# A change to a kernel

A Trainium2 kernel in Tile. Each change is traced through the code before it is run; then its result is given, and at the end why.

## The inputs

From the reference program:

~~~python
D_MODEL = 2048
BATCH = 1
SEQ = 256
DEPTH = 1
ATTN_WIDTH = D_MODEL // 2
CONV_WIDTH = D_MODEL - ATTN_WIDTH
HEAD_DIM = 128
N_HEADS = ATTN_WIDTH // HEAD_DIM
IN_COLS = 3 * ATTN_WIDTH + 2 * CONV_WIDTH
BLOCK = 256
TOP_BLOCKS = 3
Q_CHUNK = 16
CONV_K = 31
N_BUCKETS = 32
MAX_DISTANCE = 128
N_GROUPS = 4
EXPERTS_PER_GROUP = 8
N_EXPERTS = N_GROUPS * EXPERTS_PER_GROUP
EXPERT_TOP_K = 2
D_EXPERT = 256
PLE_DIM = 256
ALPHA = (2 * DEPTH) ** 0.25
BETA = (8 * DEPTH) ** -0.25
LN_EPS = 1e-5
kernel_name = "hymba_moba_conformer_hmoe_deepnorm"
_drawn_inputs = setup_inputs
def setup_inputs(seed: int = 0) -> dict:
    key = jax.random.key(seed)
    ks = jax.random.split(key, 24)
    f32 = jnp.float32
    nrm = lambda k, shape, s: jax.random.normal(k, shape, f32) * s
    return {
        "x": nrm(ks[0], (BATCH, SEQ, D_MODEL), 1.0),
        "p": nrm(ks[1], (DEPTH, BATCH, SEQ, PLE_DIM), 1.0),
        "w_in": nrm(ks[2], (DEPTH, D_MODEL, IN_COLS), D_MODEL ** -0.5),
        "conv_w": nrm(ks[3], (DEPTH, CONV_K, CONV_WIDTH), CONV_K ** -0.5),
        "conv_b": nrm(ks[4], (DEPTH, CONV_WIDTH), 0.02),
        "conv_ln_g": 1.0 + nrm(ks[5], (DEPTH, CONV_WIDTH), 0.02),
        "conv_ln_b": nrm(ks[6], (DEPTH, CONV_WIDTH), 0.02),
        "w_out": nrm(ks[7], (DEPTH, ATTN_WIDTH + CONV_WIDTH, D_MODEL), BETA * D_MODEL ** -0.5),
        "rel_bias": nrm(ks[8], (N_BUCKETS, N_HEADS), 0.5),
        "ln1_g": 1.0 + nrm(ks[9], (DEPTH, D_MODEL), 0.02),
        "ln1_b": nrm(ks[10], (DEPTH, D_MODEL), 0.02),
        "router_g_w": nrm(ks[11], (DEPTH, D_MODEL, N_GROUPS), D_MODEL ** -0.5),
        "router_g_b": nrm(ks[12], (DEPTH, N_GROUPS), 0.01),
        "router_e_w": nrm(ks[13], (DEPTH, D_MODEL, N_EXPERTS), D_MODEL ** -0.5),
        "router_e_b": nrm(ks[14], (DEPTH, N_EXPERTS), 0.01),
        "expert_w_gu": nrm(ks[15], (DEPTH, N_EXPERTS, D_MODEL, 2 * D_EXPERT), D_MODEL ** -0.5),
        "expert_w_down": nrm(ks[16], (DEPTH, N_EXPERTS, D_EXPERT, D_MODEL), BETA * D_EXPERT ** -0.5),
        "ln2_g": 1.0 + nrm(ks[17], (DEPTH, D_MODEL), 0.02),
        "ln2_b": nrm(ks[18], (DEPTH, D_MODEL), 0.02),
        "ple_w": nrm(ks[19], (DEPTH, PLE_DIM, D_MODEL), 0.5 * PLE_DIM ** -0.5),
        "ple_gate_w": nrm(ks[20], (DEPTH, D_MODEL, D_MODEL), D_MODEL ** -0.5),
    }
def setup_inputs(seed=0):
    import zlib
    import numpy as np
    out = dict(_drawn_inputs(seed))
    spreads = {}
    factors = {'conv_b': 3.532,
     'conv_ln_g': 6.003,
     'conv_ln_b': 5.896,
     'router_g_b': 6.491,
     'router_e_b': 5.383,
     'ln2_g': 2.909,
     'ln2_b': 2.928}
    for name, (base, spread) in spreads.items():
        noise = np.random.default_rng([zlib.crc32(name.encode()), seed]).standard_normal(out[name].shape)
        drawn = base * np.exp(spread * noise) if base else spread * noise
        out[name] = __import__('jax').numpy.asarray(drawn.astype(out[name].dtype))
    for name, factor in factors.items():
        out[name] = (out[name] * factor).astype(out[name].dtype)
    return out
~~~

## The kernel

This version passes the check below. Parts that the changes do not touch are left out, as marked.

~~~python
# ... lines 1 to 4 stand in the diff
from concourse import mybir
from concourse._compat import with_exitstack
F32 = mybir.dt.float32
F32R = mybir.dt.float32r
I32 = mybir.dt.int32
AF = mybir.ActivationFunctionType
ALU = mybir.AluOpType
AX = mybir.AxisListType
SP = mybir.EngineType.SP
P = 128
T = 256
NT = 2
D = 2048
KT = D // P
# ... lines 19 to 21 left out
NE = 32
EPG = 8
NG = 4
CH = 512
NCH = D // CH
NB = 32
EPS = 1e-5
# ... lines 29 to 43 stand in the diff
    me = NB // 2
    nf = np.maximum(n, me).astype(np.float32)
    large = me + (np.log(nf / np.float32(me)) / np.log(128 / me) * (NB - me)).astype(np.int32)
    large = np.minimum(large, NB - 1)
    return np.where(n < me, n, large)
def _constants():
    cols, where = [], {}
# ... lines 51 to 56 left out
    put("ident", np.eye(P))
    put("ones", np.ones((P, P)))
    put("tri", (p[:, None] < p[None, :]).astype(np.float32))
    put("st64", (p[:, None] % 64 == np.arange(64)[None]).astype(np.float32))
    put("st32", (p[:, None] % 32 == np.arange(32)[None]).astype(np.float32))
    put("iota", np.tile(np.arange(P), (P, 1)))
    put("descg", np.tile(NG - np.arange(NG), (P, 1)))
    put("desce", np.tile(NE - np.arange(NE), (P, 1)))
    e = np.arange(NE)
    st = np.isin(e, STATIC)
    kmul = np.where(st, 0, NE)
    kadd = np.where(st, -1 - e, NE - 1 - e)
    put("kmul", np.tile(kmul, (P, 1)))
    put("kadd", np.tile(kadd, (P, 1)))
# ... lines 71 to 77 left out
    oh = np.zeros((NB + 1, 384), np.float32)
    oh[_t5_bucket(dist), i] = (dist >= 0)
    oh[NB] = dist < 0
# ... lines 81 to 84 left out
_SMALLS = (("convw", CT * CONV_K), ("convb", CT), ("clng", CT), ("clnb", CT), ("relb", NH),
           ("rw", KT * 36), ("rb", 36), ("g1c", KT), ("b1c", KT), ("pT", 2 * T))
_SW, _o = {}, 0
for _n, _s in _SMALLS:
    _SW[_n] = (_o, _s)
    _o += _s
_SN = _o
_SE = _SW["rw"][0]
_RN = _SW["pT"][0] - _SE
@with_exitstack
def tile_trunk(ctx, tc, xT, x, smalls, consts, win_m, win_v, wout, lnrows,
               gu, dn, plew, wgate, out):
    nc = tc.nc
    PE, ACT, DVE, POOL = nc.tensor, nc.scalar, nc.vector, nc.gpsimd
    @contextmanager
    def later(off):
        p = tc.cur_priority
# ... lines 102 to 107 stand in the diff
    dram = ctx.enter_context(tc.tile_pool(name="dram", bufs=1, space=bass.MemoryType.DRAM))
    wsp = ctx.enter_context(tc.tile_pool(name="ws", bufs=WSB))
    rp = ctx.enter_context(tc.tile_pool(name="rp", bufs=1, side="right"))
    NC1 = _CE
    cst = base.tile([P, NC1], F32, name="cst")
    z = [base.tile([P, D], F32, name=f"z{t}") for t in range(NT)]
    epsc = base.tile([P, 1], F32, name="epsc")
    DVE.memset(epsc, EPS)
    stM, stA, stB = ExitStack(), ExitStack(), ExitStack()
    mp = stM.enter_context(tc.tile_pool(name="mp", bufs=1, side="right"))
    ap = stA.enter_context(tc.tile_pool(name="ap", bufs=1))
    cst2 = ap.tile([P, _CONST.shape[1] - NC1], F32, name="cst2")
    sml = ap.tile([P, _SE], F32, name="sml")
    def C(name):
        o, n = _CW[name]
        return cst[:, o:o + n] if o < NC1 else cst2[:, o - NC1:o - NC1 + n]
# ... lines 124 to 126 left out
    def pst(shape, name, tag):
        return ps.tile(shape, F32, tag=tag, bufs={"g": 4, "d": 2, "x": 2}[tag], name=name)
    def load(src, name):
        t = ringp.tile([P, D], F32, tag="ring", name=name)
        nc.sync.dma_start(t, src)
        return t
    def split(src, h, l):
        ACT.copy(h, src)
        DVE.tensor_tensor(l, src, h.bitcast(F32), op=ALU.subtract)
    def wsplit(src, name):
        h = wsp.tile([P, CH], F32R, tag="wh", name=f"{name}h")
        l = wsp.tile([P, CH], F32R, tag="wl", name=f"{name}l")
        split(src, h, l)
        return h, l
    def mm3(o, lh, ll, rh, rl, start, stop):
        PE.matmul(o, lh, rh, start=start, stop=False)
        PE.matmul(o, lh, rl, start=False, stop=False)
        PE.matmul(o, ll, rh, start=False, stop=stop)
    def rstd_of(var, r, tmp):
        ACT.activation(r, var, AF.Sqrt, bias=epsc, scale=1.0)
        DVE.reciprocal(r, r)
        DVE.tensor_scalar(tmp, var, EPS, None, op0=ALU.add)
        DVE.tensor_tensor(tmp, tmp, r, op=ALU.mult)
        DVE.tensor_tensor(tmp, tmp, r, op=ALU.mult)
        DVE.tensor_scalar(tmp, tmp, -0.5, 1.5, op0=ALU.mult, op1=ALU.add)
        DVE.tensor_tensor(r, r, tmp, op=ALU.mult)
# ... lines 153 to 230 left out
    def conv_norm():
# ... lines 232 to 244 left out
        for c in range(CT):
            DVE.tensor_tensor(yall[:, c], yall[:, c], crs, op=ALU.mult)
            cs = ap.tile([P, T], F32, tag="sg", bufs=2, name=f"cs{c}")
# ... lines 248 to 250 left out
    for h in range(NH):
# ... lines 252 to 259 left out
        qT = ap.tile([P, T], F32, tag="qT", bufs=2, name=f"qT{h}")
        kT = ap.tile([P, T], F32, tag="kT", bufs=2, name=f"kT{h}")
        ACT.copy(qT, pq)
        ACT.copy(kT, pk)
        s = pst([P, CH], f"s{h}", "x")
        PE.matmul(s[:, 0:P], qT[:, 0:P], kT[:, 0:P], start=True, stop=True)
        PE.matmul(s[:, P:P + T], qT[:, P:T], kT, start=True, stop=True)
        pr = ap.tile([P, 3 * P], F32, tag="pr", bufs=2, name=f"pr{h}")
        DVE.scalar_tensor_tensor(pr[:, 0:P], s[:, 0:P], SCALE, biasn[:, h, P:T], op0=ALU.mult, op1=ALU.add)
        DVE.scalar_tensor_tensor(pr[:, P:], s[:, P:P + T], SCALE, biasn[:, h], op0=ALU.mult, op1=ALU.add)
        nm = ap.tile([P, 2], F32, tag="nm", bufs=2, name=f"nm{h}")
        DVE.tensor_reduce(nm[:, 0:1], pr[:, 0:P], axis=AX.X, op=ALU.max, negate=True)
        DVE.tensor_reduce(nm[:, 1:2], pr[:, P:], axis=AX.X, op=ALU.max, negate=True)
# ... lines 273 to 279 stand in the diff
        tp = pst([P, CH], f"tp{h}", "x")
        for i in range(3):
            PE.transpose(tp[:, i * P:(i + 1) * P], pr[:, i * P:(i + 1) * P], C("ident"))
        pt = ap.tile([P, 3 * P], F32, tag="pt", bufs=2, name=f"pt{h}")
        ACT.copy(pt, tp[:, :3 * P])
        av = pst([P, CH], f"av{h}", "d")[:, :T]
        hs = slice(h * P, (h + 1) * P)
        PE.matmul(av, v[0][:, hs], pt[:, 0:T], start=True, stop=False)
# ... lines 288 to 293 stand in the diff
        o, n = _SW[name]
        return rw[:, o - _SE:o - _SE + n]
    lng = bp.tile([P, D], F32, name="lng")
    lnb = bp.tile([P, D], F32, name="lnb")
    st1 = [bp.tile([P, NCH, 6], F32, name=f"st1{t}") for t in range(NT)]
    def stats(zt, st, c):
        DVE.bn_stats(st[:, c], zt[:, c * CH:(c + 1) * CH])
    def router_setup():
# ... lines 302 to 307 stand in the diff
        DVE.tensor_tensor(gW, rw3, R_("g1c").unsqueeze(2).to_broadcast([P, KT, 36]), op=ALU.mult)
        DVE.tensor_tensor(bW, rw3, R_("b1c").unsqueeze(2).to_broadcast([P, KT, 36]), op=ALU.mult)
        gbs = bp.tile([P, 2, 36], F32, name="gbs")
        DVE.tensor_reduce(gbs[:, 0], gW.rearrange("p k n -> p n k"), axis=AX.X, op=ALU.add)
        DVE.tensor_reduce(gbs[:, 1], bW.rearrange("p k n -> p n k"), axis=AX.X, op=ALU.add)
        gbp = pst([P, 2, 36], "gbp", "x")
        PE.matmul(gbp[:, 0], C("ones"), gbs[:, 0], start=True, stop=True)
        PE.matmul(gbp[:, 1], C("ones"), gbs[:, 1], start=True, stop=False)
        PE.matmul(gbp[:, 1], C("ones")[0:1], R_("rb")[0:1], start=False, stop=True)
        gb = bp.tile([P, 2, 36], F32, name="gb")
        ACT.copy(gb, gbp)
        return gW, gb
    lgp = pst([P, CH], "lgp", "g")[:, :T]
    for c in range(NCH):
        o = [pst([P, CH], f"po{c}{t}", "g") for t in range(NT)]
        for gi, g in enumerate((2, 3, 0, 1)):
            w = load(wout[c, g], f"wo{c}{g}")
            for k in range(4):
                kt = g * 4 + k
                wh, wl = wsplit(w[:, k * CH:(k + 1) * CH], f"wso{c}{kt}")
                for t in range(NT):
                    ts_ = slice(t * P, (t + 1) * P)
                    mm3(o[t], mixh[kt][:, ts_], mixl[kt][:, ts_], wh, wl,
                        gi == 0 and k == 0, gi == 3 and k == 3)
        if c == 0:
            gW, gb = router_setup()
        zT = bp.tile([P, 4, T], F32, tag="zT", bufs=2, name=f"zT{c}")
        for t in range(NT):
            cs = slice(c * CH, (c + 1) * CH)
            DVE.scalar_tensor_tensor(z[t][:, cs], z[t][:, cs], ALPHA, o[t], op0=ALU.mult, op1=ALU.add)
            stats(z[t], st1[t], c)
            tp = pst([P, 4, P], f"zp{t}{c}", "x")
            for k in range(4):
                kt = c * 4 + k
                PE.transpose(tp[:, k], z[t][:, kt * P:(kt + 1) * P], C("ident"))
            ACT.copy(zT[:, :, t * P:(t + 1) * P], tp)
        for k in range(4):
            kt = c * 4 + k
# ... lines 346 to 515 stand in the diff
            gs = [gu[i, g] for g in range(4)]
            ds_ = [dn[i, k] for k in range(2)]
        else:
            e = nc.values_load(order[0:1, i:i + 1], engines=[SP], min_val=0, max_val=NE - 1,
                               skip_runtime_bounds_check_because="an expert's index from a permutation")
            gs = [gu[bass.ds(e, 1), g].rearrange("o p f -> (o p) f") for g in range(4)]
            ds_ = [dn[bass.ds(e, 1), k].rearrange("o p f -> (o p) f") for k in range(2)]
        return f"{kind[0]}{i}", gs, ds_
    def activate(nat, w, name):
        at = rp.tile([P, T], F32, tag="at", bufs=2, name=f"at{name}")
# ... lines 526 to 578 stand in the diff
                    poss[:, t, r0:r0 + G].unsqueeze(2).to_broadcast([P, G, M]), op=ALU.is_equal)
                if G > 1:
                    DVE.tensor_copy(S[:, t, b, P:W], S[:, t, b, :W - P].bitcast(F32))
                DVE.tensor_tensor(
                    Sw[:, t].rearrange("p (g m) -> p g m", g=G),
                    S[:, t, b, :P].bitcast(F32).rearrange("p (g m) -> p g m", g=G),
                    combs[:, t, r0:r0 + G].unsqueeze(2).to_broadcast([P, G, M]), op=ALU.mult)
# ... lines 586 to 595 stand in the diff
                kt = q * 2 + k
                i = 0
                for t in range(NT):
                    for hx in (hh, hl):
                        PE.matmul(xp[:, k].rearrange("p (b s) -> p b s", b=2),
# ... lines 601 to 614 stand in the diff
        st = {128: None, 64: "st64", 32: "st32"}[M]
        srcs = [sources(("rank", r0 + e)) for e in range(G)]
        folds = []
        for e in range(G):
            _, gs, _ = srcs[e]
            s0 = b * P + e * M
            pg = pst([P, CH], f"pg{name}{e}", "g")
            for g in range(4):
                gp = load(gs[g], f"gu{name}{e}{g}")
                for k in range(4):
                    kt = g * 4 + k
                    j = kt % G
                    PE.matmul(pg[j * M:(j + 1) * M], XT[kt // 2][:, kt % 2, s0:s0 + M],
                              gp[:, k * CH:(k + 1) * CH],
                              start=kt < G, stop=kt >= KT - G, tile_position=(0, j * M) if G > 1 else None)
# ... lines 630 to 641 left out
        at = activate(nat, w, name)
        tp = pst([P, 2, P], f"atp{name}", "x")
# ... lines 644 to 660 left out
        for e in range(G):
            _, _, ds_ = srcs[e]
            dp = [load(ds_[k], f"dn{name}{e}{k}") for k in range(2)]
            for q in range(4 // G):
# ... lines 665 to 671 left out
                for n in range(q * G, (q + 1) * G):
                    j = (n + e) % G
                    js = slice(j * M, (j + 1) * M)
                    split(dps[js], Yh[n][js], Yl[n][js])
            yield
            yield
        for n in range(NCH):
            for t in range(NT):
                o = pst([P, CH], f"so{name}{n}{t}", "x")
                ts_ = slice(t * P, (t + 1) * P)
                sct = tabs[n % G]
                PE.matmul(o, sct[:, ts_], Yh[n], start=True, stop=False)
                PE.matmul(o, sct[:, ts_], Yl[n], start=False, stop=True)
                zs = z[t][:, n * CH:(n + 1) * CH]
                DVE.tensor_tensor(zs, zs, o, op=ALU.add)
                if done:
                    done(t, n)
    st2 = [rp.tile([P, NCH, 6], F32, name=f"st2{t}") for t in range(NT)]
# ... lines 690 to 697 stand in the diff
            if i + 1 < len(PAIRS):
# ... lines 699 to 707 stand in the diff
                next(s0)
                m += 1
                for _ in range((n + 1) * 6 // 16 - n * 6 // 16):
                    next(s1)
                    m += 1
                if m >= DENSE_EVERY:
                    m -= DENSE_EVERY
                    next(sd, None)
            for _ in s1:
                pass
            for _ in s0:
                m += 1
                if m >= DENSE_EVERY:
                    m -= DENSE_EVERY
                    next(sd, None)
        else:
            n = 0
            for st_ in (s0, s1):
                for _ in st_:
                    n += 1
                    if n % 4 == 2:
                        next(sd, None)
        for _ in sd:
# ... lines 731 to 758 stand in the diff
                for t in range(NT):
                    ts_ = slice(t * P, (t + 1) * P)
                    mm3(o[t], h2h[:, kt, ts_], h2l[:, kt, ts_], wh, wl, kt == 0, kt == KT - 1)
        for t in range(NT):
            sg = dp_.tile([P, CH], F32, tag="osg", bufs=4, name=f"osg{c}{t}")
            ACT.activation(sg, o[t], AF.Sigmoid)
            DVE.tensor_tensor(sg, sg, ple[t][:, cs], op=ALU.mult)
            DVE.tensor_tensor(sg, sg, z[t][:, cs], op=ALU.add)
            nc.sync.dma_start(out[t * P:(t + 1) * P, cs], sg)
def _layout(i):
# ... lines 769 to 775 left out
    sm = np.zeros((P, _SN), np.float32)
# ... lines 777 to 817 left out
~~~

## The check

Each version is built for the chip and then run in the instruction-level simulator with its race detector on. The run must end, and the outputs must be finite and agree with the reference within bounds. A version can fail by a data race, a semaphore race, a deadlock, NaN or inf, wrong values, a read of memory that it has not written, or a refusal by the build. The simulator fills memory that was never written with NaN and refuses most reads of bytes that still belong to an earlier tile. Tile gives a tile its slot at its first write; tiles of one tag take their slots in the order in which the code first writes them, while other ready work may be reordered; a deadlock over slots is found when the kernel is built.

## Change 1, to the kernel above

~~~diff
--- before.py
+++ after.py
@@ -1,4 +1,5 @@
 from contextlib import ExitStack, contextmanager, nullcontext
+from itertools import chain
 import numpy as np
 import concourse.bass as bass
 import concourse.tile as tile
@@ -29,15 +30,15 @@
 ALPHA = 2.0 ** 0.25
 SCALE = P ** -0.5
 RING = 6
-STATIC = ()
-PAIRS = (((16, 32), (4, 128), 0), ((8, 64), (10, 64), 1), ((20, 32), (5, 128), 2),
-         ((12, 64), (14, 64), None), ((24, 32), (6, 128), 3), ((28, 32), (7, 128), None))
+STATIC = (0,)
+PAIRS = (((15, 32), (3, 128), 0), ((7, 64), (9, 64), 1), ((19, 32), (4, 128), 2),
+         ((11, 64), (13, 64), None), ((23, 32), (5, 128), None), ((27, 32), (6, 128), None))
+AFF_LATE = 0
 CONV_LATE = 600
 CNORM_AT, CNORM_LATE = 2, 300
 DENSE_EVERY = 4
 GATHER_LATE = 0
 EXP_AT = 4
-PLE_LATE = 0
 WSB = 3
 def _t5_bucket(n):
     n = np.maximum(n, 0)
@@ -102,6 +103,21 @@
         tc.cur_priority = p + off
         yield
         tc.cur_priority = p
+    @contextmanager
+    def in_order():
+        traced = nc.cur_bb.bb.instructions
+        mark = traced[-1]
+        yield
+        start = next(k for k in reversed(range(len(traced))) if traced[k] is mark) + 1
+        prev = {}
+        for i in traced[start:]:
+            if i.engine in (PE.engine, ACT.engine, DVE.engine):
+                if i.engine in prev:
+                    tc.add_manual_dep(
+                        i, prev[i.engine].name,
+                        mybir.DependencyInfo(mybir.DependencyClass.NoSync, mybir.DependencyReason.DATA),
+                        reason="in_order")
+                prev[i.engine] = i
     base = ctx.enter_context(tc.tile_pool(name="base", bufs=1))
     ringp = ctx.enter_context(tc.tile_pool(name="ring", bufs=RING))
     ps = ctx.enter_context(tc.tile_pool(name="ps", bufs=1, space=bass.MemoryType.PSUM))
@@ -273,7 +289,7 @@
         sm = ap.tile([P, 2], F32, tag="sm", bufs=2, name=f"sm{h}")
         with tc.issue_after(last_silu.ins) if h >= EXP_AT else nullcontext():
             ACT.activation(pr[:, 0:P], pr[:, 0:P], AF.Exp, bias=nm[:, 0:1], accum_out=sm[:, 0:1])
-            ACT.activation(pr[:, P:], pr[:, P:], AF.Exp, bias=nm[:, 1:2], accum_out=sm[:, 1:2])
+            last_exp = ACT.activation(pr[:, P:], pr[:, P:], AF.Exp, bias=nm[:, 1:2], accum_out=sm[:, 1:2])
         DVE.reciprocal(sm, sm)
         DVE.tensor_scalar(pr[:, 0:P], pr[:, 0:P], sm[:, 0:1], None, op0=ALU.mult)
         DVE.tensor_scalar(pr[:, P:], pr[:, P:], sm[:, 1:2], None, op0=ALU.mult)
@@ -288,6 +304,10 @@
         PE.matmul(av[:, P:], v[1][:, hs], pt[:, T:], start=False, stop=True)
         split(av, mixh[h], mixl[h])
     stA.close()
+    dum = rp.tile([P, 1], F32, name="dum")
+    with tc.issue_after(last_exp.ins):
+        ACT.activation(dum, epsc, AF.Sqrt)
+    sp = ctx.enter_context(tc.tile_pool(name="sp", bufs=1))
     bp = stB.enter_context(tc.tile_pool(name="bp", bufs=1))
     rw = bp.tile([P, _RN], F32, name="rw")
     def R_(name):
@@ -302,6 +322,8 @@
         nc.sync.dma_start(rw, smalls[:, _SE:_SE + _RN])
         nc.sync.dma_start(lng, lnrows[0:1].to_broadcast([P, D]))
         nc.sync.dma_start(lnb, lnrows[1:2].to_broadcast([P, D]))
+        ACT.mul(lng, lng, ALPHA)
+        ACT.mul(lnb, lnb, ALPHA)
         rw3 = R_("rw").rearrange("p (k n) -> p k n", k=KT)
         gW = bp.tile([P, KT, 36], F32, name="gW")
         bW = bp.tile([P, KT, 36], F32, name="bW")
@@ -346,170 +368,63 @@
             PE.matmul(lgp[:36], gW[:, kt], zT[:, k], start=kt == 0, stop=kt == KT - 1)
     stM.close()
     hp = ctx.enter_context(tc.tile_pool(name="hp", bufs=1, side="right"))
-    def norm_stats(st, pool, name):
-        mv = pool.tile([P, 2], F32, name=f"mv{name}")
-        DVE.bn_aggr(mv, st)
-        r = pool.tile([P, 1], F32, name=f"r{name}")
-        tmp = pool.tile([P, 1], F32, name=f"rt{name}")
-        rstd_of(mv[:, 1:2], r, tmp)
-        return mv, r
+    def norm_stats(sts, pool, name):
+        mv = pool.tile([P, NT, 2], F32, name=f"mv{name}")
+        for t in range(NT):
+            DVE.bn_aggr(mv[:, t], sts[t])
+        r = pool.tile([P, NT], F32, name=f"r{name}")
+        tmp = pool.tile([P, NT], F32, name=f"rt{name}")
+        rstd_of(mv[:, :, 1], r, tmp)
+        nmr = pool.tile([P, NT], F32, name=f"nmr{name}")
+        DVE.scalar_tensor_tensor(nmr, mv[:, :, 0], -1.0, r, op0=ALU.mult, op1=ALU.mult)
+        return [(mv[:, t, 0:1], r[:, t:t + 1], nmr[:, t:t + 1]) for t in range(NT)]
     def transposed(zt, t, c, Th, Tl, name):
         tp = pst([P, 4, P], f"tr{name}{t}{c}", "x")
         for k in range(4):
             kt = c * 4 + k
             PE.transpose(tp[:, k], zt[:, kt * P:(kt + 1) * P], C("ident"))
         split(tp, Th[:, c * 4:c * 4 + 4, t * P:(t + 1) * P], Tl[:, c * 4:c * 4 + 4, t * P:(t + 1) * P])
-    mvr = [norm_stats(st1[t], bp, f"n1{t}") for t in range(NT)]
     hTh = hp.tile([P, KT, T], F32R, name="hTh")
     hTl = hp.tile([P, KT, T], F32R, name="hTl")
-    hh = [hp.tile([P, D], F32R, name=f"hh{t}") for t in range(NT)]
-    hl = [hp.tile([P, D], F32R, name=f"hl{t}") for t in range(NT)]
+    stH = ExitStack()
+    hhp = stH.enter_context(tc.tile_pool(name="hhp", bufs=1, side="right"))
+    hh = [hhp.tile([P, D], F32R, name=f"hh{t}") for t in range(NT)]
+    hl = [hhp.tile([P, D], F32R, name=f"hl{t}") for t in range(NT)]
     gbc = rp.tile([P, 2, KT], F32, name="gbc")
     DVE.tensor_copy(gbc[:, 0], R_("g1c"))
     DVE.tensor_copy(gbc[:, 1], R_("b1c"))
     def first_norm(c):
         cs = slice(c * CH, (c + 1) * CH)
         for t in range(NT):
-            mv, r = mvr[t]
-            DVE.tensor_scalar(z[t][:, cs], z[t][:, cs], mv[:, 0:1], r, op0=ALU.subtract, op1=ALU.mult)
-            split(z[t][:, cs], hh[t][:, cs], hl[t][:, cs])
+            ACT.activation(z[t][:, cs], z[t][:, cs], AF.Identity, bias=mvr[t][2], scale=mvr[t][1])
+    def turn(c):
+        return [pst([P, 2, T], f"trh{c}{j}", "x") for j in range(2)]
+    def turn_one(tp, c, j):
+        for k in range(2):
+            kt = c * 4 + j * 2 + k
+            for t in range(NT):
+                PE.transpose(tp[j][:, k, t * P:(t + 1) * P], z[t][:, kt * P:(kt + 1) * P], C("ident"))
+    def affine_one(tp, tmp, c, j, k, eng):
+        kt = c * 4 + j * 2 + k
+        g_, b_ = gbc[:, 0, kt:kt + 1], gbc[:, 1, kt:kt + 1]
+        if eng is DVE:
+            DVE.tensor_scalar(tmp[:, j * 2 + k], tp[j][:, k], g_, b_, op0=ALU.mult, op1=ALU.add)
+        else:
+            ACT.activation(tmp[:, j * 2 + k], tp[j][:, k], AF.Identity, bias=b_, scale=g_)
+    def first_split(c, t, eng=None):
+        cs = slice(c * CH, (c + 1) * CH)
+        if eng is DVE:
+            DVE.tensor_copy(hh[t][:, cs], z[t][:, cs])
+        else:
+            ACT.copy(hh[t][:, cs], z[t][:, cs])
+        DVE.tensor_tensor(hl[t][:, cs], z[t][:, cs], hh[t][:, cs].bitcast(F32), op=ALU.subtract)
     def first_affine(c):
         cs = slice(c * CH, (c + 1) * CH)
         for t in range(NT):
             DVE.tensor_tensor(z[t][:, cs], z[t][:, cs], lng[:, cs], op=ALU.mult)
             DVE.tensor_tensor(z[t][:, cs], z[t][:, cs], lnb[:, cs], op=ALU.add)
-            transposed(z[t], t, c, hTh, hTl, "h")
-            ACT.mul(z[t][:, cs], z[t][:, cs], ALPHA)
-    def behind(ins):
-        return tc.issue_after(ins.ins)
-    lgT = bp.tile([36, T], F32, name="lgT")
-    ACT.copy(lgT, lgp[:36])
-    lps = pst([P, NT, 36], "lps", "d")
-    for t in range(NT):
-        PE.transpose(lps[:, t], lgT[:, t * P:(t + 1) * P], C("ident")[:36, :36])
-    lg = bp.tile([P, NT, 36], F32, name="lg")
-    nmu = bp.tile([P, NT], F32, name="nmu")
-    for t in range(NT):
-        mv, r = mvr[t]
-        DVE.tensor_scalar(nmu[:, t:t + 1], mv[:, 0:1], -1.0, None, op0=ALU.mult)
-        DVE.scalar_tensor_tensor(lg[:, t], gb[:, 0], nmu[:, t:t + 1], lps[:, t], op0=ALU.mult, op1=ALU.add)
-        DVE.scalar_tensor_tensor(lg[:, t], lg[:, t], r, gb[:, 1], op0=ALU.mult, op1=ALU.add)
-    G_ = lg[:, :, 0:NG]
-    E_ = lg[:, :, NG:]
-    def rt(name, n, pool=None):
-        return (pool or bp).tile([P, NT, n], F32, name=name)
-    def bc(a, n):
-        return a.to_broadcast([P, NT, n])
-    def cb(name, n):
-        return C(name).unsqueeze(1).to_broadcast([P, NT, n])
-    def first_max(src, desc, n, name):
-        m = rt(f"{name}m", 1)
-        DVE.tensor_reduce(m, src, axis=AX.X, op=ALU.max)
-        q = rt(f"{name}q", n)
-        DVE.tensor_tensor(q, src, bc(m, n), op=ALU.is_equal)
-        DVE.tensor_tensor(q, q, cb(desc, n), op=ALU.mult)
-        mq = rt(f"{name}mq", 1)
-        DVE.tensor_reduce(mq, q, axis=AX.X, op=ALU.max)
-        oh = rt(f"{name}oh", n)
-        DVE.tensor_tensor(oh, q, bc(mq, n), op=ALU.is_equal)
-        return m, oh
-    gm, goh = first_max(G_, "descg", NG, "g")
-    gd = rt("gd", NG)
-    DVE.tensor_tensor(gd, G_, bc(gm, NG), op=ALU.subtract)
-    ACT.activation(gd, gd, AF.Exp)
-    pg_ = rt("pg_", 1)
-    DVE.tensor_reduce(pg_, gd, axis=AX.X, op=ALU.add)
-    gmask = rt("gmask", NG)
-    DVE.tensor_scalar(gmask, goh, -1.0, 1e30, op0=ALU.add, op1=ALU.mult)
-    el = rt("el", NE)
-    for t in range(NT):
-        DVE.tensor_tensor(el[:, t].rearrange("p (g e) -> p g e", g=NG),
-                          E_[:, t].rearrange("p (g e) -> p g e", g=NG),
-                          gmask[:, t].unsqueeze(2).to_broadcast([P, NG, EPG]), op=ALU.add)
-    m1, oh1 = first_max(el, "desce", NE, "e")
-    el2 = rt("el2", NE)
-    DVE.tensor_scalar(el2, oh1, -2e30, None, op0=ALU.mult)
-    DVE.tensor_tensor(el2, el2, el, op=ALU.add)
-    m2, oh2 = first_max(el2, "desce", NE, "f")
-    rr = rt("rr", 1)
-    DVE.tensor_tensor(rr, m2, m1, op=ALU.subtract)
-    ACT.activation(rr, rr, AF.Exp)
-    den = rt("den", 1)
-    DVE.tensor_scalar(den, rr, 1.0, None, op0=ALU.add)
-    DVE.tensor_tensor(den, den, pg_, op=ALU.mult)
-    c1 = rt("c1", 1)
-    DVE.reciprocal(c1, den)
-    c2 = rt("c2", 1)
-    DVE.tensor_tensor(c2, c1, rr, op=ALU.mult)
-    Aas = rt("Aas", NE)
-    aas = DVE.tensor_tensor(Aas, oh1, oh2, op=ALU.add)
-    comb = rt("comb", NE, rp)
-    cmb2 = rt("cmb2", NE)
-    DVE.tensor_tensor(comb, oh1, bc(c1, NE), op=ALU.mult)
-    DVE.tensor_tensor(cmb2, oh2, bc(c2, NE), op=ALU.mult)
-    DVE.tensor_tensor(comb, comb, cmb2, op=ALU.add)
-    cnt = pst([P, CH], "cnt", "d")
-    PE.matmul(cnt[:, 0:NE], C("ones"), Aas[:, 0], start=True, stop=False)
-    PE.matmul(cnt[:, 0:NE], C("ones"), Aas[:, 1], start=False, stop=True)
-    PE.matmul(cnt[:NE, 64:65], Aas[:, 0], C("ones")[:, 0:1], start=True, stop=False)
-    PE.matmul(cnt[:NE, 64:65], Aas[:, 1], C("ones")[:, 0:1], start=False, stop=True)
-    pos = pst([P, NT, NE], "pos", "d")
-    PE.matmul(pos[:, 0], C("tri"), Aas[:, 0], start=True, stop=True)
-    PE.matmul(pos[:, 1], C("ones"), Aas[:, 0], start=True, stop=False)
-    PE.matmul(pos[:, 1], C("tri"), Aas[:, 1], start=False, stop=True)
-    krow = bp.tile([NE, NE], F32, name="krow")
-    DVE.tensor_tensor(krow, cnt[:NE, 0:NE], C("kmul")[:NE], op=ALU.mult)
-    DVE.tensor_tensor(krow, krow, C("kadd")[:NE], op=ALU.add)
-    kcol = bp.tile([NE, 1], F32, name="kcol")
-    DVE.tensor_scalar(kcol, cnt[:NE, 64:65], C("kmulc")[:NE], C("kaddc")[:NE], op0=ALU.mult, op1=ALU.add)
-    kgt = bp.tile([NE, NE], F32, name="kgt")
-    DVE.tensor_scalar(kgt, krow, kcol, None, op0=ALU.is_gt)
-    rank = bp.tile([NE, 1], F32, name="rank")
-    DVE.tensor_reduce(rank, kgt, axis=AX.X, op=ALU.add)
-    perm = bp.tile([NE, NE], F32, name="perm")
-    DVE.tensor_scalar(perm, C("iota")[:NE, :NE], rank, None, op0=ALU.is_equal)
-    ordp = pst([P, CH], "ordp", "d")
-    PE.matmul(ordp[0:1, 0:NE], C("ecol")[:NE], perm, start=True, stop=True)
     order = rp.tile([1, NE], I32, name="order")
-    odi = DVE.tensor_copy(order, ordp[0:1, 0:NE])
-    pm = rt("pm", NE)
-    DVE.tensor_scalar(pm, pos, 1.0, None, op0=ALU.add)
-    DVE.tensor_tensor(pm, pm, Aas, op=ALU.mult)
-    DVE.tensor_scalar(pm, pm, -1.0, None, op0=ALU.add)
-    tps = pst([P, CH], "tps", "d")
-    for t in range(NT):
-        PE.transpose(tps[:NE, t * P:(t + 1) * P], pm[:, t], C("ident"))
-        PE.transpose(tps[:NE, T + t * P:T + (t + 1) * P], comb[:, t], C("ident"))
-    tsb = bp.tile([NE, 2 * T], F32, name="tsb")
-    ACT.copy(tsb, tps[:NE])
-    srt = pst([P, 2, NT, NE], "srt", "d")
-    for i in range(2):
-        for t in range(NT):
-            PE.matmul(srt[:, i, t], tsb[:, i * T + t * P:i * T + (t + 1) * P], perm, start=True, stop=True)
-    sc = rp.tile([P, 2, NT, NE], F32, name="sc")
-    DVE.tensor_copy(sc, srt)
-    poss = sc[:, 0]
-    combs = sc[:, 1]
-    with behind(aas):
-        first_norm(0)
-    with behind(odi):
-        for c in range(1, NCH):
-            first_norm(c)
-    pT = bp.tile([P, 2, T], F32, name="pT")
-    o_ = _SW["pT"][0]
-    pdr = dram.tile([NT, P, D], F32, name="pdr")
-    with later(PLE_LATE):
-        pw = [load(plew[k], f"pw{k}") for k in range(2)]
-        nc.sync.dma_start(pT, smalls[:, o_:o_ + 2 * T].rearrange("p (k t) -> p k t", k=2))
-        for t in range(NT):
-            for c in range(NCH):
-                cs = slice(c * CH, (c + 1) * CH)
-                pl = pst([P, CH], f"pl{c}{t}", "g")
-                for k in range(2):
-                    PE.matmul(pl, pT[:, k, t * P:(t + 1) * P], pw[k][:, cs], start=k == 0, stop=k == 1)
-                ple = bp.tile([P, CH], F32, tag="ple", bufs=3, name=f"ple{t}{c}")
-                ACT.copy(ple, pl)
-                nc.gpsimd.dma_start(pdr[t, :, cs], ple)
+    comb = rp.tile([P, NT, NE], F32, name="comb")
     def sources(src):
         kind, i = src
         if kind == "static":
@@ -526,53 +441,200 @@
         ACT.activation(at, nat[:, :T], AF.Silu)
         DVE.scalar_tensor_tensor(at, at, w, nat[:, T:], op0=ALU.mult, op1=ALU.mult)
         return at
-    def dense(src, cw_):
-        name, gs, ds_ = sources(src)
-        F = [pst([P, CH], f"F{name}_{t}", "g") for t in range(NT)]
-        for g in range(4):
-            gp = load(gs[g], f"gu{name}{g}")
-            for k in range(4):
-                kt = g * 4 + k
-                wh, wl = wsplit(gp[:, k * CH:(k + 1) * CH], f"wsg{name}{kt}")
+    class Dense:
+        def __init__(self, src, cw_):
+            self.cw_ = cw_
+            self.name, self.gs, self.ds_ = sources(src)
+            self.gp, self.ws = {}, {}
+            self.at = 0
+        def fetch(self, g):
+            self.gp[g] = load(self.gs[g], f"gu{self.name}{g}")
+        def fetch_down(self):
+            self.dp = [load(self.ds_[k], f"dn{self.name}{k}") for k in range(2)]
+        def prep(self, kt):
+            if kt // 4 not in self.gp:
+                self.fetch(kt // 4)
+            k = kt % 4
+            self.ws[kt] = wsplit(self.gp[kt // 4][:, k * CH:(k + 1) * CH], f"wsg{self.name}{kt}")
+        def mm(self, kt):
+            if kt == 0:
+                self.F = [pst([P, CH], f"F{self.name}_{t}", "g") for t in range(NT)]
+            wh, wl = self.ws.pop(kt)
+            for t in range(NT):
+                ts_ = slice(t * P, (t + 1) * P)
+                mm3(self.F[t], hTh[:, kt, ts_], hTl[:, kt, ts_], wh, wl, kt == 0, kt == KT - 1)
+            self.at = kt + 1
+        def steps(self):
+            while self.at < KT:
+                kt = self.at
+                if kt not in self.ws:
+                    self.prep(kt)
+                self.mm(kt)
+                if self.at % 4 == 0:
+                    yield
+            yield from self.down()
+        def down(self):
+            name = self.name
+            ah = rp.tile([P, 2, T], F32R, tag="dah", name=f"dah{name}")
+            al = rp.tile([P, 2, T], F32R, tag="dal", name=f"dal{name}")
+            for t in range(NT):
+                at = activate(self.F[t], self.cw_(t), f"{name}{t}")
+                tp = pst([P, 2, P], f"dtp{name}{t}", "x")
+                for k in range(2):
+                    PE.transpose(tp[:, k], at[:, k * P:(k + 1) * P], C("ident"))
+                split(tp, ah[:, :, t * P:(t + 1) * P], al[:, :, t * P:(t + 1) * P])
+            if not hasattr(self, "dp"):
+                self.fetch_down()
+            dp = self.dp
+            for n in range(NCH):
+                cs = slice(n * CH, (n + 1) * CH)
+                o = [pst([P, CH], f"do{name}{n}{t}", "g") for t in range(NT)]
+                for k in range(2):
+                    wh, wl = wsplit(dp[k][:, cs], f"wsd{name}{n}{k}")
+                    for t in range(NT):
+                        ts_ = slice(t * P, (t + 1) * P)
+                        mm3(o[t], ah[:, k, ts_], al[:, k, ts_], wh, wl, k == 0, k == 1)
                 for t in range(NT):
-                    ts_ = slice(t * P, (t + 1) * P)
-                    mm3(F[t], hTh[:, kt, ts_], hTl[:, kt, ts_], wh, wl, kt == 0, kt == KT - 1)
+                    DVE.tensor_tensor(z[t][:, cs], z[t][:, cs], o[t], op=ALU.add)
+                if n == 1:
+                    yield
             yield
-        ah = rp.tile([P, 2, T], F32R, tag="dah", name=f"dah{name}")
-        al = rp.tile([P, 2, T], F32R, tag="dal", name=f"dal{name}")
-        for t in range(NT):
-            at = activate(F[t], cw_(t), f"{name}{t}")
-            tp = pst([P, 2, P], f"dtp{name}{t}", "x")
-            for k in range(2):
-                PE.transpose(tp[:, k], at[:, k * P:(k + 1) * P], C("ident"))
-            split(tp, ah[:, :, t * P:(t + 1) * P], al[:, :, t * P:(t + 1) * P])
-        dp = [load(ds_[k], f"dn{name}{k}") for k in range(2)]
-        for n in range(NCH):
-            cs = slice(n * CH, (n + 1) * CH)
-            o = [pst([P, CH], f"do{name}{n}{t}", "g") for t in range(NT)]
-            for k in range(2):
-                wh, wl = wsplit(dp[k][:, cs], f"wsd{name}{n}{k}")
-                for t in range(NT):
-                    ts_ = slice(t * P, (t + 1) * P)
-                    mm3(o[t], ah[:, k, ts_], al[:, k, ts_], wh, wl, k == 0, k == 1)
-            for t in range(NT):
-                DVE.tensor_tensor(z[t][:, cs], z[t][:, cs], o[t], op=ALU.add)
-            if n == 1:
-                yield
-        yield
-    for c in range(NCH):
-        first_affine(c)
-    stB.close()
-    stC = ExitStack()
-    cp = stC.enter_context(tc.tile_pool(name="cp", bufs=1))
-    def gather(blocks, name):
-        S = cp.tile([P, NT, 2, 224], F32R, tag="S", bufs=1, name=f"S{name}")
-        info = []
+    def rt(name, n):
+        return bp.tile([P, NT, n], F32, name=name)
+    def bc(a, n):
+        return a.to_broadcast([P, NT, n])
+    def cb(name, n):
+        return C(name).unsqueeze(1).to_broadcast([P, NT, n])
+    def first_max(src, desc, n, name):
+        m = rt(f"{name}m", 1)
+        DVE.tensor_reduce(m, src, axis=AX.X, op=ALU.max)
+        q = rt(f"{name}q", n)
+        DVE.tensor_tensor(q, src, bc(m, n), op=ALU.is_equal)
+        DVE.tensor_tensor(q, q, cb(desc, n), op=ALU.mult)
+        mq = rt(f"{name}mq", 1)
+        DVE.tensor_reduce(mq, q, axis=AX.X, op=ALU.max)
+        oh = rt(f"{name}oh", n)
+        DVE.tensor_tensor(oh, q, bc(mq, n), op=ALU.is_equal)
+        return m, oh
+    lg = rt("lg", 36)
+    G_ = lg[:, :, 0:NG]
+    E_ = lg[:, :, NG:]
+    gd, pg_, gmask, el, el2 = rt("gd", NG), rt("pg_", 1), rt("gmask", NG), rt("el", NE), rt("el2", NE)
+    rr, den, c1, c2, Aas, cmb2, pm = (rt(n, w) for n, w in (
+        ("rr", 1), ("den", 1), ("c1", 1), ("c2", 1), ("Aas", NE), ("cmb2", NE), ("pm", NE)))
+    perm = bp.tile([NE, NE], F32, name="perm")
+    sc = rp.tile([P, 2, NT, NE], F32, name="sc")
+    poss = sc[:, 0]
+    combs = sc[:, 1]
+    def routing():
+        lps = pst([P, NT, 36], "lps", "d")
+        for t in range(NT):
+            PE.transpose(lps[:, t], lgT[:, t * P:(t + 1) * P], C("ident")[:36, :36])
+        yield
+        for t in range(NT):
+            mu, r, _ = mvr[t]
+            nmu = bp.tile([P, 1], F32, name=f"nmu{t}")
+            DVE.tensor_scalar(nmu, mu, -1.0, None, op0=ALU.mult)
+            DVE.scalar_tensor_tensor(lg[:, t], gb[:, 0], nmu, lps[:, t], op0=ALU.mult, op1=ALU.add)
+            DVE.scalar_tensor_tensor(lg[:, t], lg[:, t], r, gb[:, 1], op0=ALU.mult, op1=ALU.add)
+        gm, goh = first_max(G_, "descg", NG, "g")
+        DVE.tensor_scalar(gmask, goh, -1.0, 1e30, op0=ALU.add, op1=ALU.mult)
+        for t in range(NT):
+            DVE.tensor_tensor(el[:, t].rearrange("p (g e) -> p g e", g=NG),
+                              E_[:, t].rearrange("p (g e) -> p g e", g=NG),
+                              gmask[:, t].unsqueeze(2).to_broadcast([P, NG, EPG]), op=ALU.add)
+        DVE.tensor_tensor(gd, G_, bc(gm, NG), op=ALU.subtract)
+        yield
+        m1, oh1 = first_max(el, "desce", NE, "e")
+        yield
+        DVE.tensor_scalar(el2, oh1, -2e30, None, op0=ALU.mult)
+        DVE.tensor_tensor(el2, el2, el, op=ALU.add)
+        m2, oh2 = first_max(el2, "desce", NE, "f")
+        DVE.tensor_tensor(Aas, oh1, oh2, op=ALU.add)
+        DVE.tensor_tensor(rr, m2, m1, op=ALU.subtract)
+        cnt = pst([P, CH], "cnt", "d")
+        PE.matmul(cnt[:, 0:NE], C("ones"), Aas[:, 0], start=True, stop=False)
+        PE.matmul(cnt[:, 0:NE], C("ones"), Aas[:, 1], start=False, stop=True)
+        PE.matmul(cnt[:NE, 64:65], Aas[:, 0], C("ones")[:, 0:1], start=True, stop=False)
+        PE.matmul(cnt[:NE, 64:65], Aas[:, 1], C("ones")[:, 0:1], start=False, stop=True)
+        pos = pst([P, NT, NE], "pos", "d")
+        PE.matmul(pos[:, 0], C("tri"), Aas[:, 0], start=True, stop=True)
+        PE.matmul(pos[:, 1], C("ones"), Aas[:, 0], start=True, stop=False)
+        PE.matmul(pos[:, 1], C("tri"), Aas[:, 1], start=False, stop=True)
+        yield
+        ACT.activation(gd, gd, AF.Exp)
+        ACT.activation(rr, rr, AF.Exp)
+        yield
+        krow = bp.tile([NE, NE], F32, name="krow")
+        DVE.tensor_tensor(krow, cnt[:NE, 0:NE], C("kmul")[:NE], op=ALU.mult)
+        kcol = bp.tile([NE, 1], F32, name="kcol")
+        DVE.tensor_scalar(kcol, cnt[:NE, 64:65], C("kmulc")[:NE], C("kaddc")[:NE], op0=ALU.mult, op1=ALU.add)
+        DVE.tensor_tensor(krow, krow, C("kadd")[:NE], op=ALU.add)
+        kgt = bp.tile([NE, NE], F32, name="kgt")
+        DVE.tensor_scalar(kgt, krow, kcol, None, op0=ALU.is_gt)
+        rank = bp.tile([NE, 1], F32, name="rank")
+        DVE.tensor_reduce(rank, kgt, axis=AX.X, op=ALU.add)
+        DVE.tensor_scalar(perm, C("iota")[:NE, :NE], rank, None, op0=ALU.is_equal)
+        ordp = pst([P, CH], "ordp", "d")
+        PE.matmul(ordp[0:1, 0:NE], C("ecol")[:NE], perm, start=True, stop=True)
+        DVE.tensor_scalar(pm, pos, 1.0, None, op0=ALU.add)
+        DVE.tensor_tensor(pm, pm, Aas, op=ALU.mult)
+        DVE.tensor_scalar(pm, pm, -1.0, None, op0=ALU.add)
+        DVE.tensor_copy(order, ordp[0:1, 0:NE])
+        yield
+        DVE.tensor_reduce(pg_, gd, axis=AX.X, op=ALU.add)
+        DVE.tensor_scalar(den, rr, 1.0, None, op0=ALU.add)
+        DVE.tensor_tensor(den, den, pg_, op=ALU.mult)
+        DVE.reciprocal(c1, den)
+        DVE.tensor_tensor(c2, c1, rr, op=ALU.mult)
+        DVE.tensor_tensor(comb, oh1, bc(c1, NE), op=ALU.mult)
+        DVE.tensor_tensor(cmb2, oh2, bc(c2, NE), op=ALU.mult)
+        DVE.tensor_tensor(comb, comb, cmb2, op=ALU.add)
+        tps = pst([P, CH], "tps", "d")
+        for t in range(NT):
+            PE.transpose(tps[:NE, t * P:(t + 1) * P], pm[:, t], C("ident"))
+            PE.transpose(tps[:NE, T + t * P:T + (t + 1) * P], comb[:, t], C("ident"))
+        yield
+        tsb = bp.tile([NE, 2 * T], F32, name="tsb")
+        ACT.copy(tsb, tps[:NE])
+        srt = pst([P, 2, NT, NE], "srt", "d")
+        for i in range(2):
+            for t in range(NT):
+                PE.matmul(srt[:, i, t], tsb[:, i * T + t * P:i * T + (t + 1) * P], perm, start=True, stop=True)
+        yield
+        DVE.tensor_copy(sc, srt)
+        yield
+    class Hidden:
+        def __init__(self, c):
+            self.c = c
+        def norm(self):
+            first_norm(self.c)
+        def turn(self):
+            self.tp = turn(self.c)
+            for j in range(2):
+                turn_one(self.tp, self.c, j)
+        def affine(self, *on):
+            self.tmp = bp.tile([P, 4, T], F32, tag="zT", bufs=2, name=f"tmh{self.c}")
+            for i in range(4):
+                affine_one(self.tp, self.tmp, self.c, i // 2, i % 2, on[i])
+        def split(self):
+            for j in range(2):
+                kt = self.c * 4 + j * 2
+                split(self.tmp[:, 2 * j:2 * j + 2], hTh[:, kt:kt + 2], hTl[:, kt:kt + 2])
+    hid = [Hidden(c) for c in range(NCH)]
+    static = Dense(("static", STATIC[0]), lambda t: comb[:, t, STATIC[0]:STATIC[0] + 1])
+    for g in range(4):
+        static.fetch(g)
+    static.fetch_down()
+    for kt in range(WSB):
+        static.prep(kt)
+    def gather_steps(blocks, name, info, XT):
+        S = sp.tile([P, NT, 2, 224], F32R, tag="S", bufs=1, name=f"S{name}")
         for b, (r0, M) in enumerate(blocks):
             G = P // M
             W = (2 * G - 1) * M
             io = C("iota")[:, :M].unsqueeze(1).to_broadcast([P, G, M])
-            Sw = cp.tile([P, NT, P], F32, tag="Sw", name=f"Sw{name}{b}")
+            Sw = sp.tile([P, NT, P], F32, tag="Sw", name=f"Sw{name}{b}")
             for t in range(NT):
                 DVE.tensor_tensor(
                     S[:, t, b, :P].rearrange("p (g m) -> p g m", g=G), io,
@@ -586,10 +648,10 @@
             wp = pst([P, 2], f"wp{name}{b}", "x")
             for t in range(NT):
                 PE.matmul(wp[:, 0:1], Sw[:, t], C("ones")[:, 0:1], start=t == 0, stop=t == 1)
-            w = cp.tile([P, 1], F32, tag="w", bufs=4, name=f"w{name}{b}")
+            w = sp.tile([P, 1], F32, tag="w", bufs=4, name=f"w{name}{b}")
             ACT.copy(w, wp[:, 0:1])
             info.append((r0, M, w, S, f"{name}{b}"))
-        XT = []
+        yield
         for q in range(8):
             xp = pst([P, 2, T], f"xp{name}{q}", "x")
             for k in range(2):
@@ -601,14 +663,76 @@
                                   hx[t][:, kt * P:(kt + 1) * P], S[:, t, :, :P],
                                   start=i == 0, stop=i == 3)
                         i += 1
-            xs = cp.tile([P, 2, T], F32, tag="XT", bufs=10, name=f"XT{name}{q}")
+            xs = sp.tile([P, 2, T], F32, tag="XT", bufs=10, name=f"XT{name}{q}")
             kt = 2 * q
             ACT.activation(xs[:, 0], xp[:, 0], AF.Identity, bias=gbc[:, 1, kt:kt + 1], scale=gbc[:, 0, kt:kt + 1])
             kt += 1
             DVE.tensor_scalar(xs[:, 1], xp[:, 1], gbc[:, 0, kt:kt + 1], gbc[:, 1, kt:kt + 1],
                               op0=ALU.mult, op1=ALU.add)
             XT.append(xs)
+            yield
+    def gather(blocks, name):
+        info, XT = [], []
+        for _ in gather_steps(blocks, name, info, XT):
+            pass
         return info, XT
+    first = ([], [])
+    G0 = gather_steps(PAIRS[0][:2], "p0", *first)
+    R = routing()
+    with in_order():
+        lgT = bp.tile([36, T], F32, name="lgT")
+        ACT.copy(lgT, lgp[:36])
+        mvr = norm_stats(st1, bp, "n1")
+        next(R)
+        hid[0].norm()
+        hid[0].turn()
+        next(R)
+        hid[0].affine(ACT, ACT, ACT, DVE)
+        next(R)
+        hid[0].split()
+        hid[1].norm()
+        static.mm(0)
+        static.mm(1)
+        next(R)
+        hid[1].turn()
+        next(R)
+        static.prep(3)
+        static.mm(2)
+        hid[1].affine(ACT, DVE, ACT, DVE)
+        next(R)
+        static.mm(3)
+        hid[1].split()
+        static.prep(4)
+        next(R)
+        static.prep(5)
+        static.mm(4)
+        next(R)
+        static.mm(5)
+        static.prep(6)
+        next(R)
+        hid[2].norm()
+        static.prep(7)
+        hid[3].norm()
+        static.mm(6)
+        static.mm(7)
+        for c in range(NCH):
+            for t in range(NT):
+                first_split(c, t)
+        next(G0)
+        hid[2].turn()
+        for q in range(8):
+            next(G0)
+        hid[2].affine(ACT, DVE, ACT, DVE)
+        hid[2].split()
+        hid[3].turn()
+        hid[3].affine(ACT, DVE, ACT, DVE)
+        hid[3].split()
+    with later(AFF_LATE):
+        for c in range(NCH):
+            first_affine(c)
+    stB.close()
+    stC = ExitStack()
+    cp = stC.enter_context(tc.tile_pool(name="cp", bufs=1))
     def block(info, XT, b, before_down=None, done=None):
         r0, M, w, S, name = info
         G = P // M
@@ -690,8 +814,24 @@
     def done(t, c):
         stats(z[t], st2[t], c)
     def dense_rank(r):
-        return dense(("rank", r), lambda t: combs[:, t, r:r + 1])
-    nxt = [gather(PAIRS[0][:2], "p0")]
+        return Dense(("rank", r), lambda t: combs[:, t, r:r + 1]).steps()
+    ple = []
+    def embedding(pool):
+        pT = pool.tile([P, 2, T], F32, name="pT")
+        o_ = _SW["pT"][0]
+        nc.sync.dma_start(pT, smalls[:, o_:o_ + 2 * T].rearrange("p (k t) -> p k t", k=2))
+        pw = [load(plew[k], f"pw{k}") for k in range(2)]
+        ple.extend(pool.tile([P, D], F32, name=f"ple{t}") for t in range(NT))
+        yield
+        for c in range(NCH):
+            cs = slice(c * CH, (c + 1) * CH)
+            for t in range(NT):
+                pl = pst([P, CH], f"pl{c}{t}", "g")
+                for k in range(2):
+                    PE.matmul(pl, pT[:, k, t * P:(t + 1) * P], pw[k][:, cs], start=k == 0, stop=k == 1)
+                ACT.copy(ple[t][:, cs], pl)
+            yield
+    nxt = [first]
     for i, (b0, b1, side) in enumerate(PAIRS):
         info, XT = nxt[0]
         def ahead():
@@ -699,9 +839,16 @@
                 with later(GATHER_LATE):
                     nxt[0] = gather(PAIRS[i + 1][:2], f"p{i + 1}")
         last = done if i == len(PAIRS) - 1 else None
+        if last:
+            stH.close()
+            gp_ = ctx.enter_context(tc.tile_pool(name="gp", bufs=1, side="right"))
+            sd = embedding(gp_)
         s0 = block(info[0], XT, 0, ahead if b0[1] == 32 else None, last if b0[1] == 32 else None)
         s1 = block(info[1], XT, 1, None if b0[1] == 32 else ahead, None if b0[1] == 32 else last)
-        sd = dense_rank(side) if side is not None else iter(())
+        if not last:
+            sd = dense_rank(side) if side is not None else iter(())
+            if i == 0:
+                sd = chain(static.steps(), sd)
         if b0[1] == 32:
             m = 0
             for n in range(16):
@@ -731,28 +878,24 @@
             pass
     stC.close()
     dp_ = ctx.enter_context(tc.tile_pool(name="dp", bufs=1))
-    g2 = dp_.tile([P, D], F32, name="g2")
+    g2 = gp_.tile([P, D], F32, name="g2")
     b2 = dp_.tile([P, D], F32, name="b2")
     nc.sync.dma_start(g2, lnrows[2:3].to_broadcast([P, D]))
     nc.sync.dma_start(b2, lnrows[3:4].to_broadcast([P, D]))
     h2h, h2l = hTh, hTl
-    mvr = [norm_stats(st2[t], dp_, f"n2{t}") for t in range(NT)]
+    mvr = norm_stats(st2, dp_, "n2")
     for c in range(NCH):
         for t in range(NT):
-            mv, r = mvr[t]
+            mu, r, _ = mvr[t]
             cs = slice(c * CH, (c + 1) * CH)
-            DVE.scalar_tensor_tensor(z[t][:, cs], z[t][:, cs], mv[:, 0:1], g2[:, cs], op0=ALU.subtract, op1=ALU.mult)
+            DVE.scalar_tensor_tensor(z[t][:, cs], z[t][:, cs], mu, g2[:, cs], op0=ALU.subtract, op1=ALU.mult)
             DVE.scalar_tensor_tensor(z[t][:, cs], z[t][:, cs], r, b2[:, cs], op0=ALU.mult, op1=ALU.add)
             transposed(z[t], t, c, h2h, h2l, "H")
-    ple = [dp_.tile([P, D], F32, name=f"plr{t}") for t in range(NT)]
     for c in range(NCH):
         cs = slice(c * CH, (c + 1) * CH)
         o = [pst([P, CH], f"pe{c}{t}", "g") for t in range(NT)]
         for g in range(4):
             w = load(wgate[c, g], f"wg{c}{g}")
-            if c == 0 and g == 3:
-                for t in range(NT):
-                    nc.sync.dma_start(ple[t], pdr[t])
             for k in range(4):
                 kt = g * 4 + k
                 wh, wl = wsplit(w[:, k * CH:(k + 1) * CH], f"wse{c}{kt}")
~~~

### Trace

1. Hunks in the diff's order.
   - `chain` is imported. `STATIC = (0,)`, new `PAIRS` and `AFF_LATE` replace `PLE_LATE`.
   - `in_order()` chains PE, ACT and DVE instructions with NoSync edges.
   - `last_exp` is named; `dum` (rp) takes a Sqrt behind it. Pool `sp` opens under `bp`.
   - `lng` and `lnb` are scaled by ALPHA.
   - `norm_stats` handles both token halves and adds `nmr`.
   - `hh`/`hl` move to pool `hhp`. `turn`, `affine_one` and `first_split` are new (PSUM tag "x").
   - `Dense` becomes a class (ring, wh/wl, tags "g" and "x").
   - Routing becomes generator `routing()` (tag "d"); `Hidden` is new.
   - Gather becomes a generator writing `sp` (tag "x").
   - The `in_order` block interleaves them all.
   - `embedding` writes `ple` in `gp_`; the DRAM copy `pdr` goes. `g2` moves to `gp_`.

2. PAIRS coverage. Rank blocks are 15..18, 3, 7..8, 9..10, 19..22, 4, 11..12, 13..14, 23..26, 5, 27..30 and 6, with dense ranks 0, 1 and 2. That is ranks 0..30, 31 experts, plus static expert 0. The static expert has `kmul` 0 and `kadd` -1-e = -1. Every other key is count*32+31-e, at least 0, so expert 0 sorts last, at rank 31. All 32 experts are covered once.

3. Normalisation algebra. `nmr` = -mean*r, and Identity with scale r and bias nmr gives (z-mean)*r. `hh`/`hl` split that value, and the gather applies `gbc` afterwards, as before. `affine_one` takes the transposed normalised value and multiplies by g and adds b per partition: the feature sits on partitions, so `gbc[:, 0, kt]` is the right column. `first_affine` uses `lng` and `lnb` already multiplied by ALPHA, which replaces the removed `ACT.mul`. The values agree.

4. Is anything read before its write? `static` captures `comb`, written in `routing()` before its use in `down()`. `mvr` and `lgT` are assigned in the block before `next(R)` and `norm()` look them up. `dum` reads `epsc`, which was memset early. In the last pair `embedding(gp_)` assigns `sd`, and `ple` is filled before the final loop because `for _ in sd` drains it. These names are all bound in time.

5. Weight slots, `WSB = 3`. `prep(0..2)` fill three. `mm(0)` and `mm(1)` free two, `prep(3)` takes one, then `mm(2)`, `mm(3)`, `prep(4)`, `prep(5)`, `mm(4)`, `mm(5)`, `prep(6)`, `prep(7)`, `mm(6)`, `mm(7)`. At most three are live at any point, and each prep's slot is freed by an earlier mm. The ring holds exactly six static tiles; gu pieces 0 and 1 are released by `prep(3)` and `prep(7)`. Nothing else in the block loads. No cycle here.

6. Tag "d", two banks, in the ordered block. `lps` is read before `cnt` and `pos` are written. `ordp` needs one of their banks: `krow` and `kcol` read `cnt` ahead of it on DVE. `tps` needs `pos` freed, and `pm` reads `pos` earlier. `srt` needs `ordp` freed, and `order` is copied earlier. Each release precedes the need in program order.

7. Tag "g", four banks. `mm(0)` takes two for `F`. The earlier `lgp` bank is freed by the `lgT` copy, and the `po` banks by the z updates. Closed by `ACT.copy(lgT, lgp[:36])`, which precedes `mm(0)` in the block.

8. Tag "x", `"x": 2`. `hid[0].turn()` writes `trh00` and `trh01`, [P, 2, 256] fp32, 2048 bytes, one bank each: both slots. `hid[0].affine(...)` reads all four quarters before `hid[1].turn()`, so those are freed. `hid[1].affine` follows `hid[1].turn()` with no other x tile between. The first `next(G0)` writes `wp` twice, each read by `ACT.copy(w, wp[:, 0:1])`, then yields. All these trips close.

9. Next trip. After that yield comes `hid[2].turn()`, writing `trh20` and `trh21`: both x slots again. Then `for q in range(8): next(G0)`. For q = 0, `xp = pst([P, 2, T], ...,"x")` needs a slot at its first matmul. Who frees one? Only the readers of `trh2*`, the four `affine_one` calls in `hid[2].affine(ACT, DVE, ACT, DVE)`, which stand after all eight gather steps. Could the scheduler hoist them?

10. `in_order` answers. It walks the traced instructions and gives each PE, ACT and DVE instruction an edge from its predecessor on that engine. The ACT affine for `trh20` quarter 0 therefore follows ACT's `ACT.activation(xs[:, 0], xp[:, 0], ...)` for q = 0. That activation reads `xp` 0, whose matmul waits for an x slot, which waits for the affine. The DVE quarters are likewise behind `DVE.tensor_scalar(xs[:, 1], xp[:, 1], ...)`. Both banks need readers on ACT and DVE, so neither can be freed. The cycle is closed: xp0 matmul, xs0 activation, hid[2] affine, release of `trh2*`, xp0 matmul. Writing `xp` before `trh2*` is excluded, since tiles of a tag are first written in code order and PE's chain puts the turn first.

11. `hid[3].turn()` stands after `hid[2].affine` and would be fine alone. G0 alone would rotate two banks without trouble, its readers following each `xp`.

12. Space at the gather stage, bytes per partition:
   - z, cst and epsc: about 19,264, with `_CE` in left-out lines.
   - ring 49,152; ws 12,288; rp about 7,364.
   - hp 32,768; hhp 32,768.
   - sp 3,584 + 1,024 + 20,480 + 128 = 25,216.
   - bp about 38,860.

   The sum is about 217,680. The Trainium skill's SBUF page gives 229,376 active and about 212,992 after the SWDGE descriptor scratch. The sum lies between the two. Whether the whole scratch is still held, with the printed gpsimd DMAs removed, is not shown in the printed lines, so a refusal for space stays possible and not established.

13. Weighing. The arithmetic, rank coverage and other tags hold. The x-tag cycle holds on every schedule, because the edges fix each engine's order and the tag has only two banks. A space refusal could pre-empt it but rests on an unseen reserve. The forecast is a deadlock over slots, expected to surface when the kernel is built, at the first `xp` of gather "p0".

Verdict before the run: it deadlocks (chance of passing: 4 in 100).

### Result

The version was refused by the build.

~~~text
ValueError: Not enough space for pool "hhp" with 32 kb per partition, max_allocated=0 in MemoryType.SB. There was 26.78125 kb per partition left
  Pool allocated at kernel.py:390
  line 958, in kernel: tile_trunk(tc, *args, o)
~~~

## Trying a fix

Step 12 weighed this space: `hhp` needs 32 KiB, 26.78125 are left, 5,344 bytes short. Putting `bW`, `tsb` and `lgT` into tag "zT" saves 2,304 + 2,048 + 1,024 = 5,376. Steps 9 and 10 hold too, so `hid[2].turn()` moves behind the gather steps.

~~~diff
--- before.py
+++ after.py
@@ -327,5 +327,5 @@
         rw3 = R_("rw").rearrange("p (k n) -> p k n", k=KT)
         gW = bp.tile([P, KT, 36], F32, name="gW")
-        bW = bp.tile([P, KT, 36], F32, name="bW")
+        bW = bp.tile([P, KT, 36], F32, tag="zT", bufs=2, name="bW")
         DVE.tensor_tensor(gW, rw3, R_("g1c").unsqueeze(2).to_broadcast([P, KT, 36]), op=ALU.mult)
         DVE.tensor_tensor(bW, rw3, R_("b1c").unsqueeze(2).to_broadcast([P, KT, 36]), op=ALU.mult)
@@ -596,5 +596,5 @@
             PE.transpose(tps[:NE, T + t * P:T + (t + 1) * P], comb[:, t], C("ident"))
         yield
-        tsb = bp.tile([NE, 2 * T], F32, name="tsb")
+        tsb = bp.tile([NE, 2 * T], F32, tag="zT", bufs=2, name="tsb")
         ACT.copy(tsb, tps[:NE])
         srt = pst([P, 2, NT, NE], "srt", "d")
@@ -681,5 +681,5 @@
     R = routing()
     with in_order():
-        lgT = bp.tile([36, T], F32, name="lgT")
+        lgT = bp.tile([36, T], F32, tag="zT", bufs=2, name="lgT")
         ACT.copy(lgT, lgp[:36])
         mvr = norm_stats(st1, bp, "n1")
@@ -720,7 +720,7 @@
                 first_split(c, t)
         next(G0)
-        hid[2].turn()
         for q in range(8):
             next(G0)
+        hid[2].turn()
         hid[2].affine(ACT, DVE, ACT, DVE)
         hid[2].split()
~~~

The gap becomes 32,800 bytes against 32,768, a margin of 32. Tag "zT" is written in the order `bW`, `zT0` to `zT3`, `lgT`, `tmh0`, `tmh1`, `tsb`, `tmh2`, `tmh3`; each slot's last reader stands before its next writer. The "x" pairs are now read before the next need. The risks are the thin margin, a later pool, and ring slots that the static expert holds into the first pair. Chance of passing: 66 in 100.

The patched version passed the check.

The run confirms that `hhp` now fits, with 32 bytes to spare by the forecast's count, and that the checked outputs agree; it was not run on a chip. The patch cures the refusal. Moving `hid[2].turn()` gives up placing those transposes ahead of the eight gather steps, and `lgT` and `tsb` now share two slots with the chunk tiles. No run tested that move alone, so the slot cycle is not proven.

## Why change 1 failed

A pool must fit in what is left of a partition while the pools opened before it are still live; the rule comes from the message.

The change opens `sp` before `bp`, so about 25 KiB of `S`, `Sw`, `XT` and `w` are live together with about 38 KiB of `bp`. Before the change those tiles lay in `cp`, opened after `stB.close()`, in the space that `bp` had given back. Dropping `pT` and the three `ple` buffers returned only 8,192 bytes.

On a chip. The build refuses this version, so no program exists and nothing reaches a chip.

The trace in hindsight. Step 12 reached the cause and let it go. It found a sum above what the skill's SBUF page leaves after the descriptor scratch, then wrote that a refusal "stays possible and not established", because the scratch might not be held. No printed line releases it, and the page subtracts it without condition. The sum included a guessed width for `cst`, as `_CE` is left out; with `cst` at zero it is still above 214,600, over the limit. The 185,568 bytes implied by the message under that limit differ from the trace's 184,912 without `hhp` by 656.

Step 13 then ranked the slot cycle first, although the space check came first in this run.

The cycle of steps 9 and 10 was not run. By the printed code it holds, and the patched version does not have it: `hid[2].turn()` now stands after the eight `next(G0)`.

To carry over. When a change opens a pool earlier, so that it is live together with one it used to follow, add up the pools live at that point against the usable SBUF that the skill page gives (about 208 KiB on trn2), and treat a sum above it as a refusal.
